# A change to a kernel

A Trainium2 kernel in Tile for eight cores. Each change is traced through the code before it is run; then its result is given, and at the end why.

## The inputs

From the reference program:

~~~python
D_MODEL = 1024
BATCH = 1
SEQ = 256
DEPTH = 2
GRID_W = 64
CTX_LEN = 256
HEAD_DIM = 64
RET_HEADS = 4
RET_DK = 64
RET_DV = 128
RET_CHUNK = 128
NA_HEADS = 8
NA_ROWS = 8
NA_COLS = 16
GQA_Q_HEADS = 8
GQA_KV_HEADS = 2
GQA_GROUP = GQA_Q_HEADS // GQA_KV_HEADS
Q_BLOCK = 128
D_FF = 4 * D_MODEL
ROPE_BASE = 10000.0
NORM_EPS = 1e-6
NEG_INF = -1e30
RET_QK_W = RET_HEADS * RET_DK
RET_V_W = RET_HEADS * RET_DV
NA_W = NA_HEADS * HEAD_DIM
GQA_Q_W = GQA_Q_HEADS * HEAD_DIM
GQA_KV_W = GQA_KV_HEADS * HEAD_DIM
SPLIT_SIZES = (RET_QK_W, RET_QK_W, RET_V_W, RET_V_W, NA_W, NA_W, NA_W,
               GQA_Q_W, GQA_KV_W, GQA_KV_W, D_MODEL, D_MODEL, D_MODEL)
SPLIT_POINTS = tuple(int(v) for v in np.cumsum(SPLIT_SIZES)[:-1])
IN_W = int(sum(SPLIT_SIZES))
kernel_name = "hybrid_retention_natten_gqa_dit_block"
_drawn_inputs = setup_float32
def setup_float32(seed: int = 0) -> dict:
    key = jax.random.key(0)
    ks = jax.random.split(key, 24)
    f32 = jnp.float32
    d = D_MODEL
    def nrm(k, shape, scale):
        return jax.random.normal(k, shape, f32) * scale
    decay_base = jnp.log(2.0 ** (5.0 + jnp.arange(RET_HEADS, dtype=f32)) - 1.0)
    return {
        "x": nrm(ks[0], (BATCH, SEQ, d), 1.0),
        "c": nrm(ks[1], (BATCH, d), 1.0),
        "ctx": nrm(ks[2], (BATCH, CTX_LEN, d), 1.0),
        "c_ctx": nrm(ks[3], (d,), 1.0),
        "w_mod": nrm(ks[4], (DEPTH, d, 6 * d), 0.5 * d ** -0.5),
        "b_mod": nrm(ks[5], (DEPTH, 6 * d), 0.02),
        "g_pre_mix": 1.0 + nrm(ks[6], (DEPTH, d), 0.1),
        "g_post_mix": 1.0 + nrm(ks[7], (DEPTH, d), 0.1),
        "g_pre_mlp": 1.0 + nrm(ks[8], (DEPTH, d), 0.1),
        "g_post_mlp": 1.0 + nrm(ks[9], (DEPTH, d), 0.1),
        "w_in": nrm(ks[10], (DEPTH, d, IN_W), d ** -0.5),
        "ret_decay_logit": decay_base + nrm(ks[11], (DEPTH, 2, RET_HEADS), 0.1),
        "na_rel_bias": nrm(ks[12], (DEPTH, NA_HEADS, 2 * NA_ROWS - 1, 2 * NA_COLS - 1), 0.1),
        "gqa_q_norm": 1.0 + nrm(ks[13], (DEPTH, HEAD_DIM), 0.1),
        "gqa_k_norm": 1.0 + nrm(ks[14], (DEPTH, HEAD_DIM), 0.1),
        "w_br_ret": nrm(ks[15], (DEPTH, RET_V_W, d), RET_V_W ** -0.5),
        "w_br_na": nrm(ks[16], (DEPTH, NA_W, d), NA_W ** -0.5),
        "w_br_gqa": nrm(ks[17], (DEPTH, GQA_Q_W, d), GQA_Q_W ** -0.5),
        "w_out": nrm(ks[18], (DEPTH, d, d), d ** -0.5),
        "w_mlp_in": nrm(ks[19], (DEPTH, d, D_FF), d ** -0.5),
        "w_mlp_out": nrm(ks[20], (DEPTH, D_FF, d), D_FF ** -0.5),
    }
def setup_float32(seed=0):
    import zlib
    import numpy as np
    out = dict(_drawn_inputs(seed))
    spreads = {}
    factors = {'na_rel_bias': 8.0, 'gqa_q_norm': 8.0, 'gqa_k_norm': 8.0}
    for name, (base, spread) in spreads.items():
        noise = np.random.default_rng([zlib.crc32(name.encode()), seed]).standard_normal(out[name].shape)
        drawn = base * np.exp(spread * noise) if base else spread * noise
        out[name] = __import__('jax').numpy.asarray(drawn.astype(out[name].dtype))
    for name, factor in factors.items():
        out[name] = (out[name] * factor).astype(out[name].dtype)
    return out
def setup_inputs():
    return {k: jnp.asarray(v).astype(jnp.bfloat16) for k, v in setup_float32(0).items()}
~~~

## The kernel

This version passes the check below.

~~~python
import numpy as np
import ml_dtypes
import concourse.bass as bass
from concourse import mybir
BF = mybir.dt.bfloat16
F32 = mybir.dt.float32
FH = mybir.dt.float16
A = mybir.AluOpType
AF = mybir.ActivationFunctionType
AX = mybir.AxisListType
G8 = [list(range(8))]
ALL = ("core_a", "core_b", "hbm")
EPS = 1e-6
def input_shard_spec():
    return {
        "na_rel_bias": (None, ALL, None, None),
        "ret_decay_logit": (None, None, ("core_a", "core_b")),
        "w_br_ret": (None, None, ALL),
        "w_br_na": (None, None, ALL),
        "w_br_gqa": (None, None, ALL),
        "w_mlp_in": (None, None, ALL),
        "w_mlp_out": (None, ALL, None),
    }
def _consts():
    c = {}
    t = np.arange(256)
    inv = 10000.0 ** (-np.arange(16, dtype=np.float64) / 16)
    pos = np.stack([t // 64, t % 64], -1).astype(np.float64)
    ang = pos[:, :, None] * inv
    cos, sin = np.cos(ang), np.sin(ang)
    cf = np.stack([cos, cos], 2).reshape(256, 64)
    sf = np.stack([sin, -sin], 2).reshape(256, 64)
    def tab(a):
        return a.reshape(2, 128, 64).transpose(1, 0, 2).reshape(128, -1)
    c["rope"] = np.concatenate([tab(cf), tab(sf)], 1).astype(np.float32)
    p = np.arange(128)
    i = np.arange(256)
    ex = []
    for f in (lambda i, j: np.maximum(i - j, 0), lambda i, j: np.maximum(j - i, 0),
              lambda i, j: 256 + i - j, lambda i, j: 256 - i + j):
        m = np.stack([f(i[None, :], (kt * 128 + p)[:, None]) for kt in range(2)], 1)
        ex.append(m.reshape(128, 512))
    c["dexp"] = np.concatenate(ex, 1).astype(np.float16)
    qc = 63 - (p % 64)
    cs = np.clip(qc - 8, 0, 48)
    kc = np.arange(64)
    inw = (kc[None] >= cs[:, None]) & (kc[None] < cs[:, None] + 16)
    c["mask"] = np.where(np.broadcast_to(inw[:, None], (128, 4, 64)), 0.0, -1e30).reshape(128, 256).astype(ml_dtypes.bfloat16)
    ident = np.eye(128)
    flip = np.zeros((128, 128))
    for b in range(2):
        for q in range(64):
            flip[b * 64 + 63 - q, b * 64 + q] = 1
    c["idf"] = np.concatenate([ident, flip, np.ones((128, 128))], 1).astype(ml_dtypes.bfloat16)
    c["idh"] = np.eye(128).astype(np.float16)
    kind = np.zeros((8, 128, 2))
    kind[:4, :, 0] = 1
    kind[4:, :, 1] = 1
    c["kind"] = kind.astype(np.float32)
    return c
def kernel(tc, ins, outs):
    nc = tc.nc
    C = {k: nc.inline_tensor(v, name="cst_" + k) for k, v in _consts().items()}
    pid = nc.sync.partition_id()
    nc.scalar.preload_act_table_set("natural_log_exp_and_others")
    def after(dmas, inst):
        for d in (dmas if isinstance(dmas, list) else [dmas]):
            tc.add_manual_dep(d.ins, inst.ins.name, mybir.DependencyInfo(mybir.DependencyClass.Sync, mybir.DependencyReason.DATA), reason="load order")
    def order(inst, prev):
        tc.add_manual_dep(inst.ins, prev.ins.name, mybir.DependencyInfo(mybir.DependencyClass.NoSync, mybir.DependencyReason.DATA), reason="issue order")
    chain = []
    def wl(d, depth=2):
        if len(chain) >= depth:
            after(d, chain[-depth])
        chain.append(d)
        return d
    out = outs[0]
    from contextlib import ExitStack
    with ExitStack() as es:
        con = es.enter_context(tc.sbuf_pool(name="con", bufs=1))
        wp = es.enter_context(tc.sbuf_pool(name="wp", bufs=1))
        wk = es.enter_context(tc.sbuf_pool(name="wk", bufs=1))
        lp = es.enter_context(tc.sbuf_pool(name="lp", bufs=2))
        pp = es.enter_context(tc.psum_pool(name="pp", bufs=1))
        def sb(pool, shape, dt, name, tag=None, bufs=None):
            kw = {}
            if bufs:
                kw["bufs"] = bufs
            return pool.tile(shape, dt, name=name, tag=tag or name, **kw)
        def psS(name):
            return pp.tile([128, 512], F32, name=name, tag="PS", bufs=4)
        def psP(name):
            return pp.tile([128, 512], F32, name=name, tag="PS", bufs=4)
        def psT(name, dt=BF):
            return pp.tile([128, 8, 128], dt, name=name, tag="T", bufs=2)
        def psO(name):
            return pp.tile([128, 512], F32, name=name, tag="O", bufs=2)
        cc_in = sb(con, [128, 2, 8], BF, "cc_in")
        nc.sync.dma_start(out=cc_in[:, 0], in_=ins["c"][0].rearrange("(p k) -> p k", k=8))
        nc.scalar.dma_start(out=cc_in[:, 1], in_=ins["c_ctx"].rearrange("(p k) -> p k", k=8))
        idf = sb(con, [128, 3, 128], BF, "idf")
        identh_ = sb(con, [128, 128], FH, "idh")
        ident, flip, ones, identh = idf[:, 0, :], idf[:, 1, :], idf[:, 2, :], identh_[:]
        def load_wmod0(l):
            w = sb(wp, [128, 8, 768], BF, f"wmod{l}", tag="wmod")
            v = ins["w_mod"][l].rearrange("(p k) n -> p k n", k=8)
            for h in range(2):
                wl(nc.sync.dma_start(out=w[:, 4 * h:4 * h + 4, 0:256], in_=v[:, 4 * h:4 * h + 4, bass.ds(pid * 256, 256)]), 3)
            return w
        def load_wmod1(l):
            w = wmod[l]
            v = ins["w_mod"][l].rearrange("(p k) n -> p k n", k=8)
            for h in range(4):
                wl(nc.sync.dma_start(out=w[:, 2 * h:2 * h + 2, 256:768], in_=v[:, 2 * h:2 * h + 2, bass.ds(pid * 512 + 2048, 512)]), 4)
        def load_vecs(l, eng):
            vr = sb(con, [80, 128], BF, f"vr{l}")
            eng.dma_start(out=vr[0:48], in_=ins["b_mod"][l].rearrange("(k p) -> k p", p=128))
            for n, nm in enumerate(("g_pre_mix", "g_post_mix", "g_pre_mlp", "g_post_mlp")):
                eng.dma_start(out=vr[48 + 8 * n:56 + 8 * n], in_=ins[nm][l].rearrange("(k p) -> k p", p=128))
            return vr
        H64 = lambda e: bass.ds(e, 64)
        def load_win(l, dep=None):
            w = sb(wp, [128, 8, 704], BF, f"win{l}", tag="win")
            wg = sb(wp, [128, 8, 384], BF, f"wing{l}", tag="wing")
            v = ins["w_in"][l].rearrange("(k p) n -> p k n", p=128)
            o_rq, o_rk, o_rv, o_rg, o_nq, o_nk, o_nv, o_gq, o_gk, o_gv, o_g = (
                0, 256, 512, 1024, 1536, 2048, 2560, 3072, 3584, 3712, 3840)
            kv = (pid // 4) * 64
            rh = (pid // 2) * 64
            own = pid * 64
            oth = (pid // 2) * 128 + (1 - (pid % 2)) * 64
            offs = [kv + o_gk, rh + o_rk, own + o_nk, own + o_nv, kv + o_gv, own + o_rv, oth + o_rv,
                    own + o_gq, rh + o_rq, own + o_nq, own + o_rg]
            for n, e in enumerate(offs):
                d_ = wl(nc.sync.dma_start(out=w[:, :, n * 64:n * 64 + 64], in_=v[:, :, H64(e)]), 4)
                if dep is not None:
                    after(d_, dep)
            def gates(dep=None):
                for n in range(3):
                    d_ = wl(nc.sync.dma_start(out=wg[:, :, n * 128:128 + n * 128], in_=v[:, :, bass.ds(pid * 128 + (o_g + n * 1024), 128)]), 3)
                    if dep is not None:
                        after(d_, dep)
            return (w, wg), gates
        def load_wbr(l):
            w = sb(wp, [128, 3, 4, 128], BF, f"wbr{l}", tag="wbr", bufs=2)
            for n, nm in enumerate(("w_br_ret", "w_br_na", "w_br_gqa")):
                wl(nc.sync.dma_start(out=w[:, n], in_=ins[nm][l].rearrange("(p i) n -> p i n", i=4)), 4)
            return w
        def load_wout(l):
            w = sb(wp, [128, 8, 1024], BF, f"wout{l}", tag="wout")
            v = ins["w_out"][l].rearrange("(k p) n -> p k n", p=128)
            for h in range(8):
                wl(nc.sync.dma_start(out=w[:, h], in_=v[:, h]), 4)
            return w
        def load_w1(l):
            w1 = sb(wp, [128, 8, 512], BF, f"w1_{l}", tag="w1")
            v = ins["w_mlp_in"][l].rearrange("(k p) n -> p k n", p=128)
            for h in range(4):
                wl(nc.sync.dma_start(out=w1[:, 2 * h:2 * h + 2], in_=v[:, 2 * h:2 * h + 2]), 4)
            return w1
        def load_w2(l):
            w2 = sb(wp, [128, 4, 1024], BF, f"w2_{l}", tag="w2")
            v = ins["w_mlp_out"][l].rearrange("(k p) n -> p k n", p=128)
            for h in range(4):
                wl(nc.sync.dma_start(out=w2[:, h], in_=v[:, h]), 4)
            return w2
        wmod = {0: load_wmod0(0)}
        xt = []
        xin = sb(wk, [128, 4, 1024], BF, "xin", tag="part")
        for t in range(4):
            x_ = xin[:, t]
            src = ins["x"] if t < 2 else ins["ctx"]
            wl(nc.sync.dma_start(out=x_, in_=src[0, (t % 2) * 128:(t % 2) * 128 + 128, :]), 8)
            xt.append(x_)
        nc.scalar.dma_start(out=identh_[:], in_=C["idh"][:, :])
        nc.scalar.dma_start(out=idf[:].rearrange("p a b -> p (a b)"), in_=C["idf"][:, :])
        vr = {0: load_vecs(0, nc.gpsimd)}
        rope = sb(con, [128, 2, 2, 64], F32, "rope")
        bias_raw, gains, zlg = {}, {}, {}
        def load_small(l):
            br = sb(con, [128, 2, 256], BF, f"braw{l}")
            for r in range(4):
                s_ = bass.AP(ins["na_rel_bias"], l * 465 + (7 - r) * 31 - 48, [[1, 64], [31, 4], [1, 64]])
                nc.sync.dma_start(out=br[(r % 2) * 64:(r % 2) * 64 + 64, r // 2, :].rearrange("p (i k) -> p i k", i=4), in_=s_)
            bias_raw[l] = br
        def load_gz(l, eng):
            gn = sb(con, [128, 2, 64], BF, f"gain{l}")
            for n, nm in enumerate(("gqa_k_norm", "gqa_q_norm")):
                eng.dma_start(out=gn[:, n], in_=bass.AP(ins[nm], l * 64, [[0, 128], [1, 64]]))
            gains[l] = gn
            z = sb(con, [128, 2], BF, f"z{l}")
            eng.dma_start(out=z[:], in_=bass.AP(ins["ret_decay_logit"], l * 2, [[0, 128], [1, 2]]))
            zlg[l] = z
        epsc = sb(con, [128, 1], F32, "epsc")
        nc.vector.memset(epsc[:], EPS)
        ln8 = sb(con, [128, 1], F32, "ln8")
        nc.vector.memset(ln8[:], float(np.log(0.125)))
        onec = sb(con, [128, 1], F32, "onec")
        nc.vector.memset(onec[:], 1.0)
        def rsqrt(dst, src, n, b=None):
            nc.scalar.activation(dst, src, AF.Ln, bias=epsc[0:dst.shape[0]], scale=1.0 / n)
            if b is None:
                nc.scalar.activation(dst, dst, AF.Exp, scale=-0.5)
            else:
                nc.scalar.activation(dst, dst, AF.Exp, scale=-0.5, bias=b)
        def sigmoid_(dst, src, tmp, eng):
            nc.scalar.activation(tmp, src, AF.Exp, scale=-1.0)
            eng.tensor_scalar(tmp, tmp, 1e18, 1.0, op0=A.min, op1=A.add)
            nc.scalar.activation(tmp, tmp, AF.Ln)
            nc.scalar.activation(dst, tmp, AF.Exp, scale=-1.0)
        ccf = cc_in[:].rearrange("p a b -> p (a b)")
        sg = sb(con, [128, 16], F32, "sg")
        sgt = sb(con, [128, 16], F32, "sgt")
        silT = sb(con, [128, 2, 8], BF, "silT")
        sigmoid_(sg[:], ccf, sgt[:], nc.vector)
        nc.vector.tensor_tensor(out=silT[:].rearrange("p a b -> p (a b)"), in0=sg[:], in1=ccf, op=A.mult)
        def ag(dst, src, pat, n=16, form="repeat", stream=None):
            with tc.collective(replica_groups=G8, shared_outs=[dst], sems=1) as cc:
                cc.remote_dma_broadcast_einops(dst, src, remote_sem=cc.sems[0], **{form: pat})
                cc.wait_inc(cc.sems[0], 16, acquire=[dst])
        mod = {}
        vTs = {}
        def mod_compute(l, parts, prev=None, defer=False):
            blocks = list(range(0 if 0 in parts else 2, 6 if 1 in parts else 2))
            nb = len(blocks)
            mp = psO(f"modps{l}{parts[0]}")
            for n, j in enumerate(blocks):
                for k in range(8):
                    o_ = nc.tensor.matmul(mp[:, 2 * n:2 * n + 2], wmod[l][:, k, j * 128:j * 128 + 128], silT[:, :, k], start=(k == 0), stop=(k == 7))
                    if prev is not None and n == 0 and k == 0:
                        order(o_, prev)
            mo = sb(con, [128, 2 * nb], F32, f"mo{l}{parts[0]}")
            cp = nc.vector.tensor_copy(mo[:], mp[:, 0:2 * nb])
            mg = sb(con, [128, 8, 2 * nb], F32, f"mg{l}{parts[0]}")
            if defer:
                return lambda: mod_finish(l, parts, mo, mg)
            mod_finish(l, parts, mo, mg)
            return cp
        def mod_finish(l, parts, mo, mg):
            ag(mg[:], mo[:], "R p c -> S p R c")
            if 0 in parts:
                vp = psT(f"vps{l}")
                nc.tensor.transpose(vp[:, 0, 0:80], vr[l][:], ident[0:80, 0:80])
                vT = sb(con, [128, 80], F32, f"vT{l}")
                nc.vector.tensor_copy(vT[:], vp[:, 0, 0:80])
                vTs[l] = vT
            vT = vTs[l]
            gv = lambda n: vT[:, 48 + 8 * n:56 + 8 * n].unsqueeze(2).broadcast_to([128, 8, 2])
            for part in parts:
                nv = 16 if part == 0 else 32
                m = sb(con, [128, nv, 2], F32, f"mod{l}{part}")
                b0 = 0 if part == 0 else 16
                c0 = 0 if part == 0 or len(parts) == 1 else 4
                nj = 2 if part == 0 else 4
                for j in range(nj):
                    nc.vector.tensor_tensor(out=m[:].rearrange("p (r j) c -> p r j c", r=8)[:, :, j, :], in0=mg[:, :, c0 + 2 * j:c0 + 2 * j + 2],
                                            in1=vT[:, b0:b0 + nv].rearrange("p (r j) -> p r j", r=8)[:, :, j:j + 1].broadcast_to([128, 8, 2]), op=A.add)
                for v, n in (((1, 0),) if part == 0 else ((4, 2),)):
                    s_ = m[:, 8 * v - b0:8 * v - b0 + 8, :]
                    nc.vector.scalar_tensor_tensor(s_, s_, 1.0, gv(n), op0=A.add, op1=A.mult)
                for v, n in (() if part == 0 else ((2, 1), (5, 3))):
                    s_ = m[:, 8 * v - b0:8 * v - b0 + 8, :]
                    nc.vector.tensor_tensor(out=s_, in0=s_, in1=gv(n), op=A.mult)
                if part == 1 or l == 1:
                    ms = sb(con, [128, nv], F32, f"ms{l}{part}")
                    nc.vector.tensor_scalar(ms[:], m[:, :, 0], kind[:, 0:1], None, op0=A.mult)
                    nc.vector.scalar_tensor_tensor(ms[:], m[:, :, 1], kind[:, 1:2], ms[:], op0=A.mult, op1=A.add)
                    mod[l, part, "own"] = ms
                mod[l, part] = m
        cp0 = mod_compute(0, (0,))
        W_, win0_gates = load_win(0)
        win = {0: W_}
        wl(nc.sync.dma_start(out=rope[:].rearrange("p a b c -> p (a b c)"), in_=C["rope"][:, :]))
        load_gz(0, nc.sync)
        load_small(0)
        mask = sb(con, [128, 256], BF, "mask")
        nc.sync.dma_start(out=mask[:], in_=C["mask"][:, :])
        dexp = sb(con, [128, 4, 512], mybir.dt.float16, "dexp")
        wl(nc.sync.dma_start(out=dexp[:].rearrange("p a b -> p (a b)"), in_=C["dexp"][:, :]))
        kind = sb(con, [128, 2], F32, "kind")
        nc.sync.dma_start(out=kind[:], in_=C["kind"][bass.ds(pid, 1)].rearrange("a p k -> p (a k)"))
        win0_gates()
        load_wmod1(0)
        xo = sb(wk, [64, 2, 1024], BF, "xo", tag="uT")
        nc.sync.dma_start(out=xo[:, 0], in_=ins["x"][0, bass.ds((pid % 4) * 64, 64), :])
        nc.sync.dma_start(out=xo[:, 1], in_=ins["ctx"][0, bass.ds((pid % 4) * 64, 64), :])
        wbr = {0: load_wbr(0)}
        wout = {0: load_wout(0)}
        w12 = {0: (load_w1(0), load_w2(0))}
        vr[1] = load_vecs(1, nc.sync)
        load_small(1)
        load_gz(1, nc.sync)
        hT0 = sb(wk, [128, 8, 512], FH, "hT0", tag="hT", bufs=2)
        xT = sb(wk, [128, 8, 512], FH, "xT", tag="rv")
        junk = sb(wk, [128, 1024], BF, "junk", tag="x1b")
        junk2 = sb(wk, [128, 1024], BF, "junk2", tag="pt")
        xs = sb(con, [128, 4], F32, "xs")
        xr = sb(con, [128, 4], F32, "xr")
        for t in range(4):
            if t % 2 == 0:
                nc.scalar.activation(junk[:], xt[t], AF.Square, accum_out=xs[:, t:t + 1])
            else:
                nc.vector.scalar_tensor_tensor(junk2[:], xt[t], 1.0, xt[t], op0=A.mult, op1=A.mult, accum_out=xs[:, t:t + 1])
            rsqrt(xr[:, t:t + 1], xs[:, t:t + 1], 1024)
            xh = sb(lp, [128, 1024], FH, f"xh{t}", tag="xh")
            nc.vector.tensor_scalar(xh[:], xt[t], xr[:, t:t + 1], None, op0=A.mult)
            tp = psT(f"xtp{t}", FH)
            for k in range(8):
                nc.tensor.transpose(tp[:, k, :], xh[:, k * 128:k * 128 + 128], identh)
            if t % 2 == 0:
                nc.vector.tensor_copy(xT[:, :, t * 128:t * 128 + 128], tp[:])
            else:
                nc.scalar.copy(xT[:, :, t * 128:t * 128 + 128], tp[:])
        for kd in range(2):
            for k in range(8):
                eng = nc.vector
                eng.tensor_scalar(hT0[:, k, kd * 256:kd * 256 + 256],
                                  xT[:, k, kd * 256:kd * 256 + 256],
                                  mod[0, 0][:, 8 + k, kd:kd + 1], mod[0, 0][:, k, kd:kd + 1], op0=A.mult, op1=A.add)
        xres = sb(wk, [128, 8, 64], F32, "xres0")
        def residual0(prev):
            xf = sb(wk, [64, 1024], BF, "xf", tag="xo2")
            o_ = nc.vector.tensor_scalar(xf[:], xo[:, 0], kind[0:64, 0:1], None, op0=A.mult)
            nc.vector.scalar_tensor_tensor(xf[:], xo[:, 1], kind[0:64, 1:2], xf[:], op0=A.mult, op1=A.add)
            tp = psT("xotp")
            for k in range(8):
                nc.tensor.transpose(tp[:, k, 0:64], xf[:, k * 128:k * 128 + 128], ident[0:64, 0:64])
            nc.vector.tensor_copy(xres[:], tp[:, :, 0:64])
            order(o_, prev)
        def post_norm(zps, n, G, xr_, nm):
            sq = sb(wk, [128, 8, n], BF, f"sq{nm}", tag="sq")
            nc.scalar.activation(sq[:], zps, AF.Square)
            t_ = sb(wk, [128, 8, n], F32, f"pt{nm}", tag="pt")
            nc.vector.tensor_tensor(out=t_[:], in0=zps, in1=G.unsqueeze(2).broadcast_to([128, 8, n]), op=A.mult)
            sp = psO(f"ssq{nm}")
            for k in range(8):
                nc.tensor.matmul(sp[:, 0:n], ones, sq[:, k, :], start=(k == 0), stop=(k == 7))
            rs = sb(wk, [128, n], F32, f"rs{nm}", tag="rs")
            rsqrt(rs[:], sp[:, 0:n], 1024)
            xn = sb(wk, [128, 8, n], F32, f"xn{nm}", tag="xn", bufs=2)
            for h in range(2):
                hs = slice(4 * h, 4 * h + 4)
                nc.vector.tensor_tensor(out=t_[:, hs], in0=t_[:, hs], in1=rs[:].unsqueeze(1).broadcast_to([128, 4, n]), op=A.mult)
                nc.vector.tensor_tensor(out=xn[:, hs], in0=t_[:, hs], in1=xr_[:, hs], op=A.add)
            return xn
        def pre_norm(xn, n, Am, Bm, nm):
            sq = sb(wk, [128, 8, n], BF, f"sq2{nm}", tag="sq")
            t_ = sb(wk, [128, 8, n], F32, f"pt2{nm}", tag="pt")
            sp = psO(f"ssq2{nm}")
            for h in range(2):
                hs = slice(4 * h, 4 * h + 4)
                nc.scalar.activation(sq[:, hs], xn[:, hs], AF.Square)
                nc.vector.tensor_tensor(out=t_[:, hs], in0=xn[:, hs], in1=Am[:, hs].unsqueeze(2).broadcast_to([128, 4, n]), op=A.mult)
                for k in range(4 * h, 4 * h + 4):
                    nc.tensor.matmul(sp[:, 0:n], ones, sq[:, k, :], start=(k == 0), stop=(k == 7))
            rs = sb(wk, [128, n], F32, f"rs2{nm}", tag="rs")
            rsqrt(rs[:], sp[:, 0:n], 1024)
            ho = sb(wk, [128, 8, n], FH, f"ho{nm}", tag="ho", bufs=2)
            for h in range(2):
                hs = slice(4 * h, 4 * h + 4)
                nc.vector.tensor_tensor(out=t_[:, hs], in0=t_[:, hs], in1=rs[:].unsqueeze(1).broadcast_to([128, 4, n]), op=A.mult)
                nc.vector.tensor_tensor(out=ho[:, hs], in0=t_[:, hs], in1=Bm[:, hs].unsqueeze(2).broadcast_to([128, 4, n]), op=A.add)
            return ho
        def ag2(dst, src, pat, halves, form="repeat"):
            with tc.collective(replica_groups=G8, shared_outs=[dst[:]], sems=halves[0]) as cc:
                for h in range(halves[0]):
                    cc.remote_dma_broadcast_einops(halves[1](dst, h), halves[2](src, h), remote_sem=cc.sems[h], **{form: pat})
                for h in range(halves[0]):
                    cc.wait_inc(cc.sems[h], 16, acquire=[halves[1](dst, h)])
        def layer(l, hT, xres):
            last = l == 1
            ntq = 2 if last else 4
            NT = ntq * 128
            W, Wg = win[l]
            if l == 0:
                hmv = lambda k, n: hT[:, k, 0:n]
            else:
                hmv = lambda k, n: hT[:, 0:n // 64, k, :]
            def proj(o, t, k, w, **kw):
                if l == 0:
                    return nc.tensor.matmul(o, hT[:, k, t * 128:t * 128 + 128], w, **kw)
                else:
                    for hf in range(2):
                        r = nc.tensor.matmul(o[hf * 64:hf * 64 + 64], hT[:, 2 * t + hf, k, :], w, **kw)
                    return r
            rt = sb(wk, [128, 2, 2, 2, 2, 64], F32, f"rt{l}", tag="rt")
            for cs in range(2):
                for a in range(2):
                    nc.gpsimd.tensor_tensor(out=rt[:, cs, :, a, 0, :], in0=rope[:, cs], in1=gains[l][:, a, :].unsqueeze(1).broadcast_to([128, 2, 64]), op=A.mult)
                    nc.gpsimd.tensor_copy(rt[:, cs, :, a, 1, :], rope[:, cs])
            b8 = sb(wk, [128, 2, 256], BF, f"b8{l}", tag="b8")
            for t in range(2):
                nc.vector.tensor_tensor(out=b8[:, t], in0=bias_raw[l][:, t], in1=mask[:], op=A.add)
            vt = sb(wk, [128, 4, 256], BF, f"vt{l}", tag="vt")
            pT = sb(wk, [128, 2, 512], FH, f"pT{l}", tag="pT")
            nT = sb(wk, [64, 2, 512], FH, f"nT{l}", tag="nT")
            rgs = sb(wk, [128, 4, 64], F32, f"rgs{l}", tag="rgs")
            first = None
            for a in range(2):
                for t in range(4 if a == 0 else ntq):
                    nw, c0 = (448, 0) if a == 0 else (256, 448)
                    pj = psP(f"pj{l}{t}{a}")
                    for k in range(8):
                        i_ = proj(pj[:, 0:nw], t, k, W[:, k, c0:c0 + nw], start=(k == 0), stop=(k == 7))
                        first = first or i_
                    st = sb(lp, [128, 1], F32, f"st{l}{t}{a}", tag="st")
                    rstd = sb(lp, [128, 1], F32, f"rst{l}{t}{a}", tag="rst")
                    jk = sb(lp, [128, 64], F32, f"jk{l}{t}{a}", tag="jk")
                    nc.scalar.activation(jk[:], pj[:, 0:64], AF.Square, accum_out=st[:])
                    rsqrt(rstd[:], st[:], 64, ln8[:] if a else None)
                    tk = sb(lp, [128, 3, 64], FH, f"tk{l}{t}{a}", tag="tk")
                    nc.scalar.activation(tk[:, 2, :], pj[:, 128:192], AF.Copy, scale=0.125 if a else 1.0)
                    if a == 0:
                        nc.scalar.copy(vt[:, t], pj[:, 192:448])
                    else:
                        nc.scalar.copy(rgs[:, t, :], pj[:, 192:256])
                    if t < 2:
                        t1 = sb(lp, [128, 2, 64], F32, f"t1{l}{t}{a}", tag="t1")
                        u = sb(lp, [128, 2, 64], F32, f"u{l}{t}{a}", tag="u")
                        w_ = sb(lp, [128, 2, 64], F32, f"w{l}{t}{a}", tag="w")
                        x4 = pj[:, 0:128].rearrange("p (g d) -> p g d", g=2)
                        nc.vector.tensor_tensor(out=t1[:], in0=x4, in1=rt[:, 0, t, a], op=A.mult)
                        nc.vector.tensor_tensor(out=u[:], in0=x4, in1=rt[:, 1, t, a], op=A.mult)
                        sv = lambda T: T[:].rearrange("p g (x s f) -> p (g x) s f", s=2, f=16)
                        for s in range(2):
                            nc.vector.tensor_tensor(out=sv(w_)[:, :, s, :], in0=sv(t1)[:, :, s, :], in1=sv(u)[:, :, 1 - s, :], op=A.add)
                        nc.vector.tensor_scalar(tk[:, 0, :], w_[:, 0, :], rstd[:], None, op0=A.mult)
                        nc.vector.tensor_copy(tk[:, 1, :], w_[:, 1, :])
                    else:
                        nc.vector.scalar_tensor_tensor(tk[:, 0, :], pj[:, 0:64], rstd[:], gains[l][:, a, :], op0=A.mult, op1=A.mult)
                        nc.vector.tensor_copy(tk[:, 1, :], pj[:, 64:128])
                    tp = psT(f"qkT{l}{t}{a}", FH)
                    nc.tensor.transpose(tp[:, 0, :], tk[:, 0:2, :].rearrange("p a b -> p (a b)"), identh)
                    nc.tensor.transpose(tp[0:64, 1, :], tk[:, 2, :], identh)
                    tok = slice(t * 128, t * 128 + 128)
                    nc.vector.tensor_copy(pT[:, a, tok], tp[:, 0, :])
                    nc.scalar.copy(nT[:, a, tok], tp[0:64, 1, :])
            zt = sb(lp, [128, 2], F32, f"zt{l}", tag="zt")
            za = sb(lp, [128, 2], F32, f"za{l}", tag="za")
            nc.vector.tensor_scalar(za[:], zlg[l][:], -1.0, None, op0=A.mult)
            nc.vector.tensor_tensor(out=za[:], in0=za[:], in1=zlg[l][:], op=A.max)
            nc.scalar.activation(zt[:], za[:], AF.Exp, scale=-1.0)
            lg = sb(lp, [128, 2], F32, f"lg{l}", tag="lg")
            nc.scalar.activation(lg[:], zt[:], AF.Ln, bias=onec[:])
            nc.vector.tensor_scalar(za[:], zlg[l][:], 0.0, None, op0=A.min)
            nc.vector.tensor_tensor(out=lg[:], in0=za[:], in1=lg[:], op=A.subtract)
            dtmp = sb(wk, [128, 512], F32, f"dtmp{l}", tag="acc")
            dtm2 = sb(wk, [128, 512], F32, f"dtm2{l}", tag="tm")
            D = sb(wk, [128, 2, 2, 256], F32, f"D{l}", tag="D")
            Df = D[:].rearrange("p a b c -> p a (b c)")
            nc.vector.tensor_scalar(dtmp[:], dexp[:, 0], lg[:, 0:1], None, op0=A.mult)
            nc.vector.scalar_tensor_tensor(dtmp[:], dexp[:, 1], lg[:, 1:2], dtmp[:], op0=A.mult, op1=A.add)
            nc.scalar.activation(Df[:, 0], dtmp[:], AF.Exp, bias=ln8[:])
            nc.scalar.activation(dtmp[:], dexp[:, 2], AF.Exp, scale=lg[:, 0:1], bias=ln8[:])
            nc.scalar.activation(dtm2[:], dexp[:, 3], AF.Exp, scale=lg[:, 1:2], bias=ln8[:])
            nc.gpsimd.tensor_tensor(out=Df[:, 1], in0=dtmp[:], in1=dtm2[:], op=A.add)
            rsg = sb(wk, [128, 4, 64], F32, f"rsg{l}", tag="rsg")
            rtmp = sb(wk, [128, 4, 64], F32, f"rtmp{l}", tag="rtmp")
            sigmoid_(rsg[:, 0:ntq], rgs[:, 0:ntq], rtmp[:, 0:ntq], nc.vector)
            nc.gpsimd.tensor_tensor(out=rsg[:, 0:ntq], in0=rsg[:, 0:ntq], in1=rgs[:, 0:ntq], op=A.mult)
            sig = sb(wk, [128, 3, 512], BF, f"sig{l}", tag="sig")
            yT0 = sb(wk, [64, 512], BF, f"yT0{l}", tag="yT0")
            yT12 = sb(wk, [128, 512], BF, f"yT12{l}", tag="yT12")
            steps = {}
            def at(n, f):
                steps.setdefault(n, []).append(f)
            class Item:
                pass
            def softmax_item(n, t, b):
                it = Item()
                nk = 512 if t < 2 else 256
                k0 = 512 - nk
                n4 = nk // 128
                qs = slice(t * 128, t * 128 + 128)
                qT, kT, vc = (nT[:, 1, qs], nT[:, 0, k0:512], 0) if b == 1 else (pT[0:64, 1, qs], pT[0:64, 0, k0:512], 64)
                def scores():
                    it.S = psS(f"S{l}{t}{b}")
                    wb = b == 1 and t < 2
                    nc.tensor.matmul(it.S[:, 0:nk], qT, kT, start=True, stop=not wb)
                    if wb:
                        nc.tensor.matmul(it.S[:, 0:256], flip, b8[:, t], start=False, stop=True)
                def expo():
                    it.mx = sb(lp, [128, 1], F32, f"mx{l}{t}{b}", tag="mx", bufs=4)
                    nc.vector.reduce_max(it.mx[:], it.S[:, 0:nk], axis=AX.X, negate=True)
                    it.P = sb(lp, [128, 512], FH, f"Pm{l}{t}{b}", tag="Pm", bufs=3)
                    it.rs = sb(lp, [128, 1], F32, f"rsum{l}{t}{b}", tag="rsum", bufs=4)
                    nc.scalar.activation(it.P[:, 0:nk], it.S[:, 0:nk], AF.Exp, bias=it.mx[:], accum_out=it.rs[:])
                def norm():
                    nc.vector.reciprocal(it.rs[:], it.rs[:])
                    nc.vector.tensor_scalar(it.P[:, 0:nk], it.P[:, 0:nk], it.rs[:], None, op0=A.mult)
                def transp():
                    it.T = psT(f"PT{l}{t}{b}", FH)
                    for kt in range(n4):
                        nc.tensor.transpose(it.T[:, kt, :], it.P[:, kt * 128:kt * 128 + 128], identh)
                def tcopy():
                    it.PT = sb(lp, [128, 4, 128], FH, f"PTs{l}{t}{b}", tag="PTs", bufs=3)
                    if b == 1:
                        nc.vector.tensor_copy(it.PT[:, 0:n4], it.T[:, 0:n4])
                    else:
                        nc.scalar.copy(it.PT[:, 0:n4], it.T[:, 0:n4])
                def pv():
                    if b == 2:
                        Ot[t] = psO(f"O{l}{t}")
                    o = Ot[t][0:64, 0:128] if b == 2 else Ot[t][64:128, 0:128]
                    for kt in range(n4):
                        nc.tensor.matmul(o, vt[:, kt + k0 // 128, vc:vc + 64], it.PT[:, kt, :], start=(kt == 0), stop=(kt == n4 - 1))
                def ocopy():
                    nc.vector.tensor_copy(yT12[:, qs], Ot[t][:, 0:128])
                at(n, scores)
                at(n + 2, transp)
                at(n + 3, pv)
                at(n, expo)
                at(n + 2, tcopy)
                if b == 1:
                    at(n + 3, ocopy)
                at(n + 1, norm)
            Ot = {}
            R = Item()
            R.W = {}
            def ret_scores(qk, kp):
                S = psS(f"RS{l}{qk}{kp}")
                for j in range(2):
                    kt = kp * 2 + j
                    nc.tensor.matmul(S[:, j * 256:j * 256 + 256], pT[64:128, 0, kt * 128:kt * 128 + 128], pT[64:128, 1, qk * 256:qk * 256 + 256], start=True, stop=True)
                if qk not in R.W:
                    R.W[qk] = sb(lp, [128, 4, 256], BF, f"Wt{l}{qk}", tag="Wt")
                dd = Df[:, 1] if (qk == 0 and kp == 1) else Df[:, 0]
                nc.vector.tensor_tensor(out=R.W[qk][:, 2 * kp:2 * kp + 2].rearrange("p a b -> p (a b)"), in0=S[:], in1=dd, op=A.mult)
            R.O, R.ro, R.yr = {}, {}, {}
            def ret_pv(qk):
                R.O[qk] = psO(f"RO{l}{qk}")
                kts = range(0 if qk == 0 else 2, 4)
                for t2 in range(2):
                    for kt in kts:
                        nc.tensor.matmul(R.O[qk][:, t2 * 128:t2 * 128 + 128], R.W[qk][:, kt, t2 * 128:t2 * 128 + 128], vt[:, kt, 128:256], start=(kt == kts[0]), stop=(kt == 3))
                so = sb(lp, [128, 2], F32, f"so{l}{qk}", tag="so")
                for t2 in range(2):
                    jk2 = sb(lp, [128, 128], F32, f"jk2{l}{qk}{t2}", tag="jk2")
                    nc.scalar.activation(jk2[:], R.O[qk][:, t2 * 128:t2 * 128 + 128], AF.Square, accum_out=so[:, t2:t2 + 1])
                R.ro[qk] = sb(lp, [128, 2], F32, f"ro{l}{qk}", tag="ro")
                rsqrt(R.ro[qk][:], so[:], 128)
            def ret_gate(qk):
                R.yr[qk] = sb(lp, [128, 2, 64], BF, f"yr{l}{qk}", tag="yr")
                for t2 in range(2):
                    nc.vector.scalar_tensor_tensor(R.yr[qk][:, t2], R.O[qk][:, t2 * 128:t2 * 128 + 64], R.ro[qk][:, t2:t2 + 1], rsg[:, qk * 2 + t2, :], op0=A.mult, op1=A.mult)
            def ret_T(qk):
                tp = psT(f"yrT{l}{qk}")
                for t2 in range(2):
                    nc.tensor.transpose(tp[0:64, t2, :], R.yr[qk][:, t2, :], ident)
                nc.scalar.copy(yT0[:, qk * 256:qk * 256 + 256], tp[0:64, 0:2, :].rearrange("p a b -> p (a b)"))
            G = {}
            def gate_mm(b, k0, k1):
                if k0 == 0:
                    G[b] = psP(f"gp{l}{b}")
                for k in range(k0, k1):
                    R.last = nc.tensor.matmul(G[b][:, 0:NT], Wg[:, k, b * 128:128 + b * 128], hmv(k, NT), start=(k == 0), stop=(k == 7))
            gts = {}
            def gate_1(b):
                gts[b] = sb(lp, [128, 512], F32, f"gt{l}{b}", tag="gt")
                nc.scalar.activation(gts[b][:, 0:NT], G[b][:, 0:NT], AF.Exp, scale=-1.0)
            def gate_2(b):
                nc.vector.tensor_scalar(gts[b][:, 0:NT], gts[b][:, 0:NT], 1e18, 1.0, op0=A.min, op1=A.add)
            def gate_3(b):
                nc.scalar.activation(gts[b][:, 0:NT], gts[b][:, 0:NT], AF.Ln)
            def gate_4(b):
                nc.scalar.activation(sig[:, b, 0:NT], gts[b][:, 0:NT], AF.Exp, scale=-1.0)
            n = 0
            for t in range(ntq):
                for b in (2, 1):
                    softmax_item(n, t, b)
                    n += 1
            at(1, lambda: ret_scores(0, 0))
            at(2, lambda: ret_scores(0, 1))
            at(4, lambda: ret_pv(0))
            at(5, lambda: ret_gate(0))
            at(6, lambda: ret_T(0))
            if l == 0:
                at(3, lambda: ret_scores(1, 1))
                at(6, lambda: ret_pv(1))
                at(7, lambda: ret_gate(1))
                at(8, lambda: ret_T(1))
                mf = []
                at(3, lambda: mf.append(mod_compute(0, (1,), defer=True)))
            nst = n + 3 if l == 0 else n + 3
            per = 24 // (9 if l == 0 else 6)
            for c in range(0, 24, 2):
                at(c // per + 1, lambda c=c: gate_mm(c // 8, c % 8, c % 8 + 2))
            for b in range(3):
                e = (b * 8 + 6) // per + 1
                at(e + 1, lambda b=b: gate_1(b))
                at(e + 2, lambda b=b: gate_2(b))
                at(e + 2, lambda b=b: gate_3(b))
                at(e + 2, lambda b=b: gate_4(b))
            rank = {"scores": 0, "transp": 1, "pv": 2, "tcopy": 4, "expo": 5, "norm": 7, "ocopy": 6}
            EN = mybir.EngineType
            with tc.manual_schedule(engines={EN.PE, EN.Activation, EN.DVE}):
                for n in sorted(steps):
                    for f in sorted(steps[n], key=lambda f: rank.get(f.__name__, 3)):
                        f()
            if l == 0:
                mf[0]()
                residual0(R.last)
            if l == 0:
                wmod[1] = load_wmod0(1)
                load_wmod1(1)
            if l == 1:
                w12[1] = (load_w1(1), load_w2(1))
            ysrc = [lambda i: yT0[i::4, 0:NT], lambda i: yT12[64 + i:128:4, 0:NT], lambda i: yT12[i:64:4, 0:NT]]
            yA = [sb(wk, [128, 4, 512], BF, f"yA{l}{b}", tag=f"yA{b}") for b in range(3)]
            with tc.collective(replica_groups=G8, shared_outs=[y_[:] for y_ in yA], sems=3) as cc:
                for b in (0, 2, 1):
                    for i in range(4):
                        cc.remote_dma_broadcast_einops(yA[b][:, i, 0:NT], ysrc[b](i), remote_sem=cc.sems[b], repeat="R p f -> S (R p) f")
                for b in (0, 2, 1):
                    cc.wait_inc(cc.sems[b], 64, acquire=[yA[b][:]])
            y2 = sb(wk, [128, 512], BF, f"y2{l}", tag="y2")
            acc = sb(wk, [128, 512], F32, f"acc{l}", tag="acc")
            tm = sb(wk, [128, 512], F32, f"tm{l}", tag="tm")
            for n, b in enumerate((0, 2, 1)):
                bp = psP(f"bp{l}{b}")
                for i in range(4):
                    i_ = nc.tensor.matmul(bp[:, 0:NT], wbr[l][:, b, i, :], yA[b][:, i, 0:NT], start=(i == 0), stop=(i == 3))
                d = acc if n == 0 else tm
                nc.vector.tensor_tensor(out=d[:, 0:NT], in0=bp[:, 0:NT], in1=sig[:, b, 0:NT], op=A.mult)
                if n:
                    o_ = y2 if n == 2 else acc
                    nc.vector.tensor_tensor(out=o_[:, 0:NT], in0=acc[:, 0:NT], in1=tm[:, 0:NT], op=A.add)
            nt = NT // 8
            yx = sb(wk, [128, 8, 64], BF, f"yx{l}", tag="yx")
            ag(yx[:, :, 0:nt], y2[:, 0:NT].rearrange("p (s t) -> p s t", t=nt), "R p S t -> S p R t", form="rearrange")
            zp = psS(f"zp{l}")
            zv = zp[:, 0:8 * nt].rearrange("p (m t) -> p m t", t=nt)
            for m in range(8):
                for k in range(8):
                    i_ = nc.tensor.matmul(zv[:, m, :], wout[l][:, k, m * 128:m * 128 + 128], yx[:, k, 0:nt], start=(k == 0), stop=(k == 7))
                    if l == 0 and m == 0 and k == 0:
                        win[1], win1_gates = load_win(1, i_)
            if l == 0:
                msv = lambda v: mod[0, 1, "own"][:, 8 * v - 16:8 * v - 8]
            else:
                msv = lambda v: mod[1, 1][:, 8 * v - 16:8 * v - 8, 0]
            xn = post_norm(zv, nt, msv(2), xres, f"a{l}")
            ho = pre_norm(xn, nt, msv(4), msv(3), f"a{l}")
            h2 = sb(wk, [128, 8, 8, nt], FH, f"h2{l}", tag="hT", bufs=2)
            nh = 2 - l
            kh = 8 // nh
            ag2(h2, ho, "R p k t -> S p R k t", (nh, lambda x, h: x[:, :, kh * h:kh * h + kh, :], lambda x, h: x[:, kh * h:kh * h + kh, :]))
            w1, w2 = w12[l]
            uT = sb(wk, [128, 4, 512], BF, f"uT{l}", tag="uT")
            ups = [psP(f"up{l}{m}") for m in range(4)]
            for hh in range(nh):
                for m in range(4):
                    for k in range(kh * hh, kh * hh + kh):
                        i_ = nc.tensor.matmul(ups[m][:, 0:NT], w1[:, k, m * 128:m * 128 + 128], h2[:, :, k, :], start=(k == 0), stop=(k == 7))
            if l == 0:
                win1_gates(i_)
                wbr[1] = load_wbr(1)
                wout[1] = load_wout(1)
            for m in range(4):
                up = ups[m]
                ru = sb(lp, [128, 512], BF, f"ru{l}{m}", tag="ru")
                nc.scalar.activation(ru[:, 0:NT], up[:, 0:NT], AF.Relu)
                nc.vector.tensor_tensor(out=uT[:, m, 0:NT], in0=ru[:, 0:NT], in1=ru[:, 0:NT], op=A.mult)
            if l == 0:
                mod_compute(1, (0, 1))
            part = sb(wk, [128, 8, 8, nt], BF, f"part{l}", tag="part")
            for m in range(8):
                mp = psP(f"mp{l}{m}")
                for k in range(4):
                    nc.tensor.matmul(mp[:, 0:NT], w2[:, k, m * 128:m * 128 + 128], uT[:, k, 0:NT], start=(k == 0), stop=(k == 3))
                src = mp[:, 0:NT].rearrange("p (s t) -> p s t", t=nt)
                if m % 2:
                    nc.vector.tensor_copy(part[:, :, m, :], src)
                else:
                    nc.scalar.copy(part[:, :, m, :], src)
            rv = sb(wk, [128, 8, 8, nt], BF, f"rv{l}", tag="rv")
            ag2(rv, part, "R p S m t -> S p R m t", (nh, lambda x, h: x[:, :, kh * h:kh * h + kh, :], lambda x, h: x[:, :, kh * h:kh * h + kh, :]), form="rearrange")
            zp2 = psS(f"zq{l}")
            for hh in range(nh):
                for r in range(8):
                    nc.tensor.matmul(zp2[:, hh * kh * nt:(hh * kh + kh) * nt], ident, rv[:, r, hh * kh:hh * kh + kh].rearrange("p m t -> p (m t)"), start=(r == 0), stop=(r == 7))
            zv2 = zp2[:, 0:8 * nt].rearrange("p (m t) -> p m t", t=nt)
            return post_norm(zv2, nt, msv(5), xn, f"b{l}")
        x1 = layer(0, hT0, xres)
        m1l = mod[1, 0, "own"]
        h1 = pre_norm(x1, 64, m1l[:, 8:16], m1l[:, 0:8], "h1")
        hT1 = sb(wk, [128, 8, 8, 64], FH, "hT1", tag="hT", bufs=2)
        ag2(hT1, h1, "R p k t -> S p R k t", (2, lambda x, h: x[:, :, 4 * h:4 * h + 4, :], lambda x, h: x[:, 4 * h:4 * h + 4, :]))
        x1b = sb(wk, [128, 8, 64], BF, "x1b")
        nc.gpsimd.tensor_copy(x1b[:], x1[:])
        x1g = sb(wk, [128, 8, 8, 64], BF, "x1g", tag="rv")
        ag(x1g[:], x1b[:], "R p k t -> S p R k t")
        xr1 = sb(wk, [128, 8, 32], BF, "xr1")
        nc.sync.dma_start(out=xr1[:], in_=x1g[:, bass.ds(pid // 2, 1), :, bass.ds((pid % 2) * 32, 32)].rearrange("p a k t -> p (a k) t"))
        x2 = layer(1, hT1, xr1)
        x2b = sb(wk, [128, 8, 32], BF, "x2b")
        nc.vector.tensor_copy(x2b[:], x2[:])
        tp = psT("otp")
        for k in range(8):
            nc.tensor.transpose(tp[0:32, k, :], x2b[:, k, :], ident)
        xo2 = sb(wk, [32, 1024], BF, "xo2")
        nc.vector.tensor_copy(xo2[:], tp[0:32].rearrange("p k f -> p (k f)"))
        og = sb(wk, [128, 2, 1024], BF, "og", tag="uT")
        with tc.collective(replica_groups=G8, shared_outs=[og[:]], sems=1) as cc:
            for i in range(2):
                cc.remote_dma_broadcast_einops(og[:, i, :], xo2[i::2, :], remote_sem=cc.sems[0], repeat="R p f -> S (R p) f")
            cc.wait_inc(cc.sems[0], 32, acquire=[og[:]])
        nc.sync.dma_start(out=out[0].rearrange("(p i) f -> p i f", i=2), in_=og[:])
~~~

## The check

Each version is built for the chip and then run in the instruction-level simulator with its race detector on. The run must end, and the outputs must be finite and agree with the reference within bounds. A version can fail by a data race, a semaphore race, a deadlock, NaN or inf, wrong values, a read of memory that it has not written, or a refusal by the build. The simulator fills memory that was never written with NaN and refuses most reads of bytes that still belong to an earlier tile. Tile gives a tile its slot at its first write; tiles of one tag take their slots in the order in which the code first writes them, while other ready work may be reordered; a deadlock over slots is found when the kernel is built.

## Change 1, to the kernel above

~~~diff
--- before.py
+++ after.py
@@ -479,9 +479,10 @@
                     nc.tensor.matmul(it.S[:, 0:nk], qT, kT, start=True, stop=not wb)
                     if wb:
                         nc.tensor.matmul(it.S[:, 0:256], flip, b8[:, t], start=False, stop=True)
-                def expo():
+                def maxi():
                     it.mx = sb(lp, [128, 1], F32, f"mx{l}{t}{b}", tag="mx", bufs=4)
                     nc.vector.reduce_max(it.mx[:], it.S[:, 0:nk], axis=AX.X, negate=True)
+                def expo():
                     it.P = sb(lp, [128, 512], FH, f"Pm{l}{t}{b}", tag="Pm", bufs=3)
                     it.rs = sb(lp, [128, 1], F32, f"rsum{l}{t}{b}", tag="rsum", bufs=4)
                     nc.scalar.activation(it.P[:, 0:nk], it.S[:, 0:nk], AF.Exp, bias=it.mx[:], accum_out=it.rs[:])
@@ -507,21 +508,25 @@
                 def ocopy():
                     nc.vector.tensor_copy(yT12[:, qs], Ot[t][:, 0:128])
                 at(n, scores)
-                at(n + 2, transp)
-                at(n + 3, pv)
-                at(n, expo)
-                at(n + 2, tcopy)
+                at(n + 1, maxi)
+                at(n + 1, expo)
+                at(n + 2, norm)
+                at(n + 3, transp)
+                at(n + 3, tcopy)
+                at(n + 4, pv)
                 if b == 1:
-                    at(n + 3, ocopy)
-                at(n + 1, norm)
+                    at(n + 4, ocopy)
             Ot = {}
             R = Item()
             R.W = {}
+            R.S = {}
             def ret_scores(qk, kp):
-                S = psS(f"RS{l}{qk}{kp}")
+                S = R.S[qk, kp] = psS(f"RS{l}{qk}{kp}")
                 for j in range(2):
                     kt = kp * 2 + j
                     nc.tensor.matmul(S[:, j * 256:j * 256 + 256], pT[64:128, 0, kt * 128:kt * 128 + 128], pT[64:128, 1, qk * 256:qk * 256 + 256], start=True, stop=True)
+            def ret_mult(qk, kp):
+                S = R.S.pop((qk, kp))
                 if qk not in R.W:
                     R.W[qk] = sb(lp, [128, 4, 256], BF, f"Wt{l}{qk}", tag="Wt")
                 dd = Df[:, 1] if (qk == 0 and kp == 1) else Df[:, 0]
@@ -533,6 +538,7 @@
                 for t2 in range(2):
                     for kt in kts:
                         nc.tensor.matmul(R.O[qk][:, t2 * 128:t2 * 128 + 128], R.W[qk][:, kt, t2 * 128:t2 * 128 + 128], vt[:, kt, 128:256], start=(kt == kts[0]), stop=(kt == 3))
+            def ret_sq(qk):
                 so = sb(lp, [128, 2], F32, f"so{l}{qk}", tag="so")
                 for t2 in range(2):
                     jk2 = sb(lp, [128, 128], F32, f"jk2{l}{qk}{t2}", tag="jk2")
@@ -569,33 +575,40 @@
                 for b in (2, 1):
                     softmax_item(n, t, b)
                     n += 1
-            at(1, lambda: ret_scores(0, 0))
-            at(2, lambda: ret_scores(0, 1))
-            at(4, lambda: ret_pv(0))
-            at(5, lambda: ret_gate(0))
-            at(6, lambda: ret_T(0))
+            def rk(f, r):
+                f.rank = r
+                return f
+            def ret_seq(n0, qk):
+                n = n0
+                for kp in range(0 if qk == 0 else 1, 2):
+                    at(n, rk(lambda kp=kp: ret_scores(qk, kp), 2))
+                    at(n + 1, rk(lambda kp=kp: ret_mult(qk, kp), 2.5))
+                    n += 1
+                at(n + 1, rk(lambda: ret_pv(qk), 5))
+                at(n + 2, rk(lambda: ret_sq(qk), 1.5))
+                at(n + 3, rk(lambda: ret_gate(qk), 5))
+                at(n + 4, rk(lambda: ret_T(qk), 6))
+            ret_seq(1, 0)
             if l == 0:
-                at(3, lambda: ret_scores(1, 1))
-                at(6, lambda: ret_pv(1))
-                at(7, lambda: ret_gate(1))
-                at(8, lambda: ret_T(1))
+                ret_seq(5, 1)
                 mf = []
-                at(3, lambda: mf.append(mod_compute(0, (1,), defer=True)))
-            nst = n + 3 if l == 0 else n + 3
-            per = 24 // (9 if l == 0 else 6)
-            for c in range(0, 24, 2):
-                at(c // per + 1, lambda c=c: gate_mm(c // 8, c % 8, c % 8 + 2))
+                at(1, rk(lambda: mf.append(mod_compute(0, (1,), defer=True)), 7))
+            per = 3
+            for c in range(0, 24, per):
+                for c1 in range(c, c + per):
+                    at(c // per + 1, rk(lambda c=c1: gate_mm(c // 8, c % 8, c % 8 + 1), 3))
             for b in range(3):
-                e = (b * 8 + 6) // per + 1
-                at(e + 1, lambda b=b: gate_1(b))
-                at(e + 2, lambda b=b: gate_2(b))
-                at(e + 2, lambda b=b: gate_3(b))
-                at(e + 2, lambda b=b: gate_4(b))
-            rank = {"scores": 0, "transp": 1, "pv": 2, "tcopy": 4, "expo": 5, "norm": 7, "ocopy": 6}
+                e = (b * 8 + 7) // per + 1
+                at(e + 1, rk(lambda b=b: gate_1(b), 8))
+                at(e + 1, rk(lambda b=b: gate_2(b), 9))
+                at(e + 2, rk(lambda b=b: gate_3(b), 8))
+                at(e + 2, rk(lambda b=b: gate_4(b), 9))
+            ranks = {"transp": 0, "scores": 1, "pv": 4, "norm": 0, "maxi": 1, "tcopy": 3, "ocopy": 4, "expo": 3.5}
+            rank = lambda f: f.rank if hasattr(f, "rank") else ranks[f.__name__]
             EN = mybir.EngineType
             with tc.manual_schedule(engines={EN.PE, EN.Activation, EN.DVE}):
                 for n in sorted(steps):
-                    for f in sorted(steps[n], key=lambda f: rank.get(f.__name__, 3)):
+                    for f in sorted(steps[n], key=rank):
                         f()
             if l == 0:
                 mf[0]()
~~~

### Trace

1. The diff, hunk by hunk.
   - Hunk 1 splits `expo` into `maxi` (DVE, tag `mx`, reads `it.S`) and `expo` (ACT, tags `Pm`, `rsum`).
   - Hunk 2 restages each softmax item: scores n, maxi/expo n+1, norm n+2, transp/tcopy n+3, pv/ocopy n+4. It also splits `ret_mult` from `ret_scores`, with the PS tile kept in `R.S`.
   - Hunk 3 splits `ret_sq` (`so`, `jk2`, `ro`) from `ret_pv`.
   - Hunk 4 adds `rk` ranks and `ret_seq`, moves `mod_compute` to step 1, issues gate matmuls one k at a time with `per = 3`, and restages gate_1 to gate_4. PSUM tags PS (4 slots), T (2) and O (2) are touched.

2. Is every function ranked? `ranks` names scores, maxi, expo, norm, transp, tcopy, pv and ocopy. Every lambda passes through `rk`, which returns f. `nst` had no reader. Inside `ret_seq`, n is local and qk is a parameter, so `lambda: ret_pv(qk)` binds the right value. The loop lambdas bind kp, c and b by default arguments. No name is missing.

3. Softmax order, item 0: scores at 0, `maxi` at 1 (rank 1) before `expo` at 1 (3.5), norm at 2, transp at 3 (0) before tcopy at 3 (3), pv at 4. Item 1 has pv at 5, then ocopy at 5. Both have rank 4, but pv is registered first and the sort is stable, so ocopy follows. Item 0 creates `Ot[0]` one step before item 1 uses it. Layer 0's last item 7 ends at step 11, layer 1's item 3 at step 7. Every read is emitted after its write.

4. Retention: `ret_seq(1, 0)` puts scores(0,0) at 1, mult at 2, scores(0,1) at 2, mult at 3, pv at 4, sq at 5, gate at 6 and T at 7. `ret_seq(5, 1)` takes only kp=1: scores 5, mult 6, pv 7, sq 8, gate 9, T 10. For qk=1, `ret_pv` reads kt 2 and 3, exactly the blocks `2 * kp:2 * kp + 2` that mult(1,1) writes. `R.ro` is set by `ret_sq` before `ret_gate` reads it. Both halves of `yT0` are written before the send in layer 0. In layer 1 NT is 256, so qk=0 suffices.

5. Gates: c = 0..2 in step 1, 6, 7, 8 in step 3, 15, 16, 17 in step 6, 21..23 in step 8. `G[0]` fills in steps 1 to 3, `G[1]` in 3 to 6, `G[2]` in 6 to 8. gate_1 stands at 4, 7 and 9. Each G has its own bank, so another group's start flag, which the Trainium skill says clears bits across the bank and written quadrants, cannot reach it. gate_2 follows gate_1 by rank, and gate_3/gate_4 are one step later. Tag `gt` (2 slots) holds one tile at a time.

6. PS slots, 4 in all. Step 0: S0. Step 1: S1, RS00 and G0 make four live tiles; then `expo` frees S0, leaving S1, RS00, G0. Step 2: S2 makes four. Then `ret_scores(0, 1)` at rank 2 needs a fifth, before mult(0,0) at 2.5 frees RS00 and before `expo` of item 1 frees S1. Is this a deadlock?

7. The RS01 matmul waits on PE. The release of RS00 needs mult(0,0), whose DVE predecessors in step 2 are norm of item 0 and maxi of item 1. Norm needs item 0's expo, an ACT instruction of step 1; maxi needs S1, a PE instruction of step 1; mult needs RS00, written in step 1, and `Df`, written before the loop. None needs RS01 or any later PE instruction. Its `Wt` slot is free as well: two slots, and layer 1 reuses ones whose readers lie in layer 0. So DVE runs ahead, frees RS00, and PE continues. A slot is given at first write and PE, ACT and DVE are separate queues, so no cycle forms. It is a stall only. Whether `manual_schedule` also fixes an order across engines is not printed; the call names a set of engines.

8. Remaining PS steps. Step 3: S2, S3, RS01, G0 are four; mult(0,1) precedes gate k=0 of G1, giving S2, S3, G0, G1. Step 4: S3, S4, G0, G1, with gate_1(0) then freeing G0. Step 5: S4, S5, G1, RS11. Step 6: S5, S6, G1, RS11, then mult frees RS11 before G2. Step 7: S6, S7, G1, G2. All fit in four. Layer 1 has the same step 2 and fewer S tiles later.

9. O slots, 2. The mod tile in step 1 is read by its `tensor_copy` at once. Step 4: Ot0, then RO0. Step 5: ocopy frees Ot0. Step 6: Ot1 takes it, and gate frees RO0 at rank 5. Step 7: ocopy frees Ot1, RO1 arrives. Step 8: Ot2. Step 9: Ot2 and RO1 are both freed. Step 10: Ot3. Two is the maximum.

10. T slots: one transp per step, read by tcopy at rank 3, and `ret_T` at rank 6 is copied at once. Two slots are enough.

11. SBUF rings. `Pm` has 3: at step s expo writes item s-1 while item s-2 awaits its transp; item s-3 was transposed at rank 0. `mx` and `rsum` have 4 with at most two live. `PTs` has 3: tcopy of item s-3 and pv of item s-4 make two live. `so`, `ro`, `yr`, `jk2` have 2 each. Nothing outruns its ring.

12. Could `mod_compute` in step 1 hang PE? It reads columns 256:768 of `wmod`, loaded by `load_wmod1(0)`, issued before the loop. Those DMAs wait through `wl` only on earlier DMAs of the chain. The DVE copy stalls for the load but waits on no later matmul. `mf[0]()` follows the loop, by which time the list is filled.

13. PSUM collisions. S is read by DVE in `maxi` and by ACT in `expo`; the bias `it.mx` orders them. RO is read by ACT in `ret_sq` and by DVE in `ret_gate`; `R.ro` orders them. G is read by ACT alone. The skill's page on PSUM makes reads of one bank quadrant by two engines at the same time an error; both data edges are present. GpSimd gains no operand.

14. `R.last` is still set by the final gate matmul (step 8) before `residual0(R.last)` uses it. Arithmetic is unchanged; operations only move.

15. Weighing: no certain fault was found. The riskiest access is the RS01 matmul of step 2 asking for a fifth PS tile, closed by `ret_mult(0, 0)` at step 2 on DVE, which needs nothing later on PE. If a cross-engine order were imposed, that point would be a deadlock at build. The forecast is a pass.

Verdict before the run: it passes the check (chance of passing: 77 in 100).

### Result

The version passed the check.

## Why change 1 passed

A near version deadlocked:

~~~text
concourse.bass_interp.DeadlockException: Deadlock detected!
Tile modps01_711 (needed by I-712, InstMatmult from kernel.py::229) is waiting for a slot of tag 'O' of pool 'pp' (bufs=2); all of that tag's slots are held by O00_697, RO00_702.
Tile wmod1_936 (needed by I-937, InstDMACopy from kernel.py::108) is waiting for a slot of tag 'wmod' of pool 'wp' (bufs=1); all of that tag's slots are held by wmod0_117.
If the tiles on a line above must be live at the same time, raise bufs= for their tag or give some of them another tag.
Core 0, ins I-713, InstMatmult from kernel.py::229 deadlocked waiting for instruction I-712, InstMatmult from kernel.py::229 to start in instruction I-713
[cut]
~~~

From that version to this one:

~~~diff
--- before.py
+++ after.py
@@ -520,11 +520,12 @@
             R = Item()
             R.W = {}
+            R.S = {}
             def ret_scores(qk, kp):
-                S = R.S = psS(f"RS{l}{qk}{kp}")
+                S = R.S[qk, kp] = psS(f"RS{l}{qk}{kp}")
                 for j in range(2):
                     kt = kp * 2 + j
                     nc.tensor.matmul(S[:, j * 256:j * 256 + 256], pT[64:128, 0, kt * 128:kt * 128 + 128], pT[64:128, 1, qk * 256:qk * 256 + 256], start=True, stop=True)
             def ret_mult(qk, kp):
-                S = R.S
+                S = R.S.pop((qk, kp))
                 if qk not in R.W:
                     R.W[qk] = sb(lp, [128, 4, 256], BF, f"Wt{l}{qk}", tag="Wt")
@@ -590,7 +591,7 @@
             ret_seq(1, 0)
             if l == 0:
-                ret_seq(3, 1)
+                ret_seq(5, 1)
                 mf = []
-                at(4, rk(lambda: mf.append(mod_compute(0, (1,), defer=True)), 7))
+                at(1, rk(lambda: mf.append(mod_compute(0, (1,), defer=True)), 7))
             per = 3
             for c in range(0, 24, per):
~~~

The near version broke at tag `O`, which has `bufs=2` and serves `modps`, `Ot` and `RO`. In the near version `mod_compute` sat at step 4 with rank 7, behind `pv` (rank 4) and `ret_pv(0)` (rank 5). The message shows it: `modps01_711` waits while `O00_697` and `RO00_702` hold both slots.

Neither could be freed. `O00` is released by `ocopy` in step 5, after item 1's `pv`, which follows the mod matmuls in the fixed PE order. `RO00` is released by `ret_gate(0)` in step 6, on DVE behind the mod `tensor_copy` and that `ocopy`. The `wmod1_936` line is likely a consequence: `wmod0_117` stays held because the mod matmuls that read it never finish.

The passing version issues `at(1, rk(lambda: mf.append(mod_compute(0, (1,), defer=True)), 7))`. The first `Ot` and `RO` come in step 4, so `modps01` finds a free slot, and its copy needs only earlier PE work. After that at most two `O` tiles are live in the issue order.

In the kernel before the change, mod stood at step 3 after `O00`; it took the second slot, and `ret_pv(0)` came only in step 4. The rule on slots comes from the message and the printed check; the cycle comes from the code.

On a chip. No chip run of this version is shown, and a pass in the simulator leaves that open.

The trace in hindsight. The forecast was right. Step 9 decided it: the mod tile in step 1, `Ot0` and `RO0` in step 4, and two live tiles at most, which is the count the near version broke. Steps 6 to 8 recount correctly: step 2 asks for a fifth `PS` tile, and `ret_mult(0, 0)` frees one without later PE work. The doubt left open in step 7, whether `manual_schedule` fixes an order across engines that would deadlock there, is settled by the pass: that request blocks nothing for ever. Step 12 traced what the mod copy waits for, but did not ask what a later placement would do.

To carry over. When work is moved inside a fixed per-engine order, count the live tiles of each shared PSUM tag at the new position, and check that whatever frees a slot does not stand behind the waiting instruction on its own engine or on one it feeds.
